# A change to a kernel

A Trainium2 kernel in raw Bass. Each change is traced through the code before it is run; then its result is given, and at the end why.

## The inputs

From the reference program:

~~~python
D_MODEL = 1024
BATCH = 1
SEQ = 512
DEPTH = 1
HEAD_DIM = 64
A_HEADS = 8
A_Q_RANK = 256
A_V_LATENT = 128
IDX_HEADS = 8
IDX_DIM = 64
B_HEADS = 8
D_FF = 2816
MAX_TOPK = 256
Q_BLOCK = 128
ROPE_THETA = 10000.0
EPS = 1e-6
A_WIDTH = A_HEADS * HEAD_DIM
B_WIDTH = B_HEADS * HEAD_DIM
IN_SPLITS = (A_Q_RANK, HEAD_DIM, A_V_LATENT, IDX_DIM, IDX_HEADS,
             B_WIDTH, B_WIDTH, B_WIDTH, D_MODEL, D_MODEL)
IN_COLS = sum(IN_SPLITS)
CHUNK = 64
D_MIX = D_MODEL
M_HEADS = 4
M_WIDTH = D_MIX // 2
M_HEAD_DIM = M_WIDTH // M_HEADS
CONV_WIDTH = 4
A_HEADS_2 = 4
A_WIDTH_2 = D_MIX - M_WIDTH
A_HEAD_DIM = A_WIDTH_2 // A_HEADS_2
A_QK_DIM = A_HEAD_DIM // 2
IN_SIZES = (2 * M_WIDTH, M_WIDTH, M_WIDTH, M_HEADS, M_HEADS, A_WIDTH_2, A_WIDTH_2, A_WIDTH_2)
IN_COLS_2 = sum(IN_SIZES)
IN_SPLITS_2 = tuple(int(s) for s in np.cumsum(IN_SIZES)[:-1])
N_GROUPS = 4
EXPERTS_PER_GROUP = 8
N_EXPERTS = N_GROUPS * EXPERTS_PER_GROUP
TOP_K = 2
D_EXPERT = D_MODEL // 2
def setup_inputs(seed=0):
    out = dict(first_inputs(seed))
    for name, value in second_inputs(seed + 1).items():
        if name != "x":
            out[name + "_2"] = value
    return out
def setup_inputs(seed=0):
    import zlib
    import numpy as np
    out = dict(_drawn_inputs(seed))
    spreads = {}
    factors = {'g_cq': 3.033,
     'g_q_a': 5.344,
     'g_k_a': 6.546,
     'g_ffn2': 3.176,
     'norm1_w_2': 2.833,
     'b_igate_2': 64.0,
     'conv_b_2': 37.592,
     'm_norm_w_2': 40.44,
     'q_norm_w_2': 5.538,
     'k_norm_w_2': 5.764,
     'lambda_k1_2': 64.0,
     'a_norm_w_2': 33.112,
     'b_group_2': 29.056,
     'b_expert_2': 39.336,
     'norm2_w_2': 8.0}
    for name, (base, spread) in spreads.items():
        noise = np.random.default_rng([zlib.crc32(name.encode()), seed]).standard_normal(out[name].shape)
        drawn = base * np.exp(spread * noise) if base else spread * noise
        out[name] = __import__('jax').numpy.asarray(drawn.astype(out[name].dtype))
    for name, factor in factors.items():
        out[name] = (out[name] * factor).astype(out[name].dtype)
    return out
~~~

## The kernel

This version passes the check below. Parts that the changes do not touch are left out, as marked.

~~~python
import collections
import contextlib
import functools
import itertools
import numpy as np
import concourse.bass as bass
from concourse import mybir
F32 = mybir.dt.float32
F32R = mybir.dt.float32r
I32 = mybir.dt.int32
ALU = mybir.AluOpType
ACT = mybir.ActivationFunctionType
# ... lines 13 to 19 left out
NB = 32
BLK = 64
NX = 15
NBIG = 10
BIG = 8192
COLS = {}
def _cols():
    at = 0
# ... lines 28 to 73 left out
        self.t, self.before, self.at = t, before, at
class Ring:
    def __init__(self, tiles):
        self.slots = collections.deque([t, None, n] for n, t in enumerate(tiles))
    def take(self, until):
        t, before, at = self.slots.popleft()
# ... lines 80 to 87 left out
        before, self.until[n] = self.until[n], until
# ... lines 89 to 91 left out
class Counts:
# ... lines 93 to 95 left out
        self.sems, self.n, self.at, self.real, self.engine = {}, {}, {}, False, None
# ... lines 97 to 100 left out
    def did(self, stream, *key, by=1):
        name = stream if by == 16 else self.OWN.get(stream, self.engine)
        n = self.n[name] = self.n.get(name, 0) + by
        if not self.real:
            assert (stream,) + key not in self.at, (stream, key)
            self.at[(stream,) + key] = name, n
        assert self.at[(stream,) + key] == (name, n)
        return self.sem(name), by
    def after(self, stream, *key):
        if not self.real:
            return None, 1
        name, n = self.at[(stream,) + key]
        return self.sem(name), n
class Nothing:
    def then_inc(self, sem, by):
        return self
# ... lines 117 to 119 left out
    def wait_ge(self, sem, value):
        if self.e is not None and self.passed.get(id(sem), 0) < value:
            self.passed[id(sem)] = value
            self.e.wait_ge(sem, value)
# ... lines 124 to 131 left out
    def tensor_tensor(self, *a, **k):
        return self.e.tensor_tensor(*a, **k) if self.e is not None else Nothing()
# ... lines 134 to 151 left out
    def dma_start(self, *a, **k):
        return self.e.dma_start(*a, **k) if self.e is not None else Nothing()
# ... lines 154 to 159 left out
def build(nc, A, out):
    with contextlib.ExitStack() as ctx:
        counts = Counts(nc, ctx)
        did, after = counts.did, counts.after
# ... lines 164 to 172 left out
        def pair(shape, name="t"):
# ... lines 174 to 213 left out
        units = []
        ahead = [AHEAD]
        def unit(parts, k, n, until, whole=False, raw=None):
# ... lines 217 to 229 left out
        def dense(steps, key, parts, K, act, until, ready=None, n=None, raw=None):
# ... lines 231 to 270 left out
        def ffn(gate, up, down, gain, nxt):
# ... lines 272 to 275 left out
            for half in range(2):
                for m in range(11):
                    c0, key = (half * 11 + m) * 128, (gain, half, m)
                    first = half == m == 0
# ... lines 280 to 316 left out
        REG = [(0, 0, 0), (1, 0, 512), (2, 0, 1024), (1, 384, 896)]
        PARTS = ((0, 0, 512), (1, 512, 512), (2, 1024, 256))
        def mixer1():
# ... lines 320 to 443 left out
            def turn_p(p):
                i, _, hh = jobs[2 * p]
# ... lines 446 to 448 left out
            def expand(grp):
                i, g, _ = jobs[4 * grp]
# ... lines 451 to 719 left out
            for m in range(8):
                b = dense(steps, ("wo", m), wcols("w_out", m * 128, 128), 8, mg, ("x", "mix1", m))
                if m == 0:
                    first = steps.pop()
                    continue
                if m == 1:
                    second = steps.pop()
# ... lines 727 to 732 left out
        def mixer2():
# ... lines 734 to 752 left out
            M.raw, cv = sb([128, 515], F32, "raw"), ring(2, [128, 512], "cv")
            M.mq, M.mk = [pair([128, 512], "mq") for _ in range(2)], [pair([128, 512], "mk") for _ in range(2)]
            sos, M.em = ring(2, [128, 512], "so"), sb([128, 512], F32, "em")
            M.sel = sb([128, 4], F32R, "sel")
            assert place[0] <= top_end
# ... lines 758 to 760 left out
            def conv_in(m):
                s = Step("conv_in", m=m, bank=convs[m], y=cv.take(("conv", m)), before=prev[0])
# ... lines 763 to 943 left out
            M.aq.append(pair([128, 512], "aq"))
            M.ak.append(pair([128, 512], "ak"))
            p0, p1 = ring(3, [128, 512], "p0"), ring(2, [128, 512], "p1")
            M.PT = pair([128, 4, 512], "PT")
            M.st = sb([128, 16, 4], F32, "st")
            M.wr = nc.alloc_sbuf_tensor_at("router_weights", [128, 8, 64], F32, offset=x_place + 28672)
            M.fold = nc.alloc_sbuf_tensor_at("router_fold", [128, 36], F32, offset=x_place + 30720)
            probs, outs, M.parts = {}, [0], []
            def add_out(m, half, src, ready):
                if half == 0:
                    b = dense(steps, ("w2o", half, m), wcols("w_out_2", m * 128, 128, 0, 4), 4, src, ("x", "mixh", m), ready)
                else:
                    if m % 4 == 0:
                        M.pair = [unit([(0, wcols("w_out_2", 512 * (m // 4), 512, 4 + 2 * k2, 2))], 2, 512, ("mm", "w2o", 1, m + 3)) for k2 in range(2)]
                    b = banks.take(("x", "mix2", m))
                    add(Step("out_half", key=("w2o", 1, m), unit=M.pair[m % 4 // 2], units=M.pair, m=m, bank=b, ready=ready))
                left.append(Step("add_x", key=(("mixh", "mix2")[half], m), bank=b, m=m, by=None, ready=("mm", "w2o", half, m)))
# ... lines 961 to 1071 left out
            assert outs[0] == 8
            return steps, M
        NGR = 2
        def moe():
# ... lines 1076 to 1078 left out
            M.xt = nc.alloc_sbuf_tensor_at("xt", [128, 4, 1024], F32, offset=M2.ha_place)
            assert M2.ha_end - M2.ha_place == 16384 and M2.ha_place - mark0 == 2 * BIG
            place[0] = M2.ha_end + NBIG * BIG
# ... lines 1082 to 1095 left out
            both = sb([128, 256], F32, "em32")
            M.R["em"], M.R["a32"] = both[:, 0:128].rearrange("p (a n) -> p a n", n=32), both[:, 128:256].rearrange("p (a n) -> p a n", n=32)
            M.R["over"] = both[:, 0:224].rearrange("p (a n) -> p a n", n=7)
            GE = sb([128, 8, 3, NB + NX + 1], F32, "ge")
            M.R["GE"], M.R["ge"], M.R["Br"], M.R["B"] = GE, GE[:, :, 0, :], GE[:, :, 1, 0:NB + NX], GE[:, :, 2, 0:NB + NX]
            M.lgT = M.R["J"][:, :, :].rearrange("p a b -> p (a b)")
            assert place[0] <= rows_at + 4096 * NGR + 4096
# ... lines 1103 to 1113 left out
            add(Step("first", banks=[banks.take(("xT", 0, c)) for c in range(2)]))
            place[0] = x_place
            M.sg, M.hF = [[sb([128, 4 * BLK], F32, name) for _ in range(2)] for name in ("sgT", "hF")]
            M.yo = pair([128, 1024], "yo")
            M.gu = [sb([128, 512], F32, "guS") for _ in range(2)]
            assert place[0] <= x_place + 16384
# ... lines 1120 to 1125 left out
            M.ohr = nc.alloc_sbuf_tensor_at("onehot", [128, 512], F32R, offset=place[0])
            M.oh, M.toks = [sb([128, 512], F32, name) for name in ("oh", "toks")]
            low_end = wH_place + 4096 * NSPLIT
            areas = [(wH_place - 4096 * (NSTAGE - at), until) for _, until, at in stages.slots] + [(wH_place + 4096 * at, until) for _, until, at in highs.slots]
            areas = sorted((at, at + 4096, until) for at, until in areas) + [(place[0], x_place + 49152, ("mm", "aqk", 3, 1))]
            areas += [(mark0, M2.ha_place, ("mm", "w2o", 0, 7)), (M2.ha_end, M2.ha_end + 16384, ("ha", 3)), (M2.ha_end + 16384, M2.ha_end + NBIG * BIG, ("mm", "dval", 3)),
                      (top_end, top_end + 6144, ("mm", "factors"))]
            freed = [("mm", "aqk", 3, 1), ("mm", "dval", 3), ("mm", "w2o", 0, 7), ("ha", 3)] + [("mm", "w2o", 1, m) for m in range(8)] + [("mm", "router"), ("mm", "factors")]
            spots = [low_end - BIG * (k + 1) for k in range((low_end - place[0]) // BIG)] + [mark0, mark0 + BIG] + [M2.ha_end + BIG * k for k in range(NBIG)]
            bigs = []
            for spot in spots:
                over = [until for a, b, until in areas if a < spot + BIG and spot < b]
                bigs.append((max(freed.index(e) for e in over), spot, over))
            bigs.sort()
# ... lines 1140 to 1150 stand in the diff
            xg = {}
            def fetch(n):
                xg[n] = M.xg.take(("mm", "xT", n, 1) if n < NB else ("mm", "xT", n))
                add(Step("fetch", n=n, xg=xg[n]))
            def turn_x(n):
                if n < NB:
                    add(Step("turn_pair", n=n, xg=xg[n], banks=[banks.take(("xT", n, c), at) for c, at in enumerate((2, 4))]))
                else:
                    add(Step("turn_x", n=n, xg=xg[n], bank=banks.take(("xT", n), 2)))
            def of(n, name, c):
                if name == "w_down_2":
                    return A[name][n].rearrange("(p k) n -> p k n", p=128)[:, 2 * c:2 * c + 2, :]
                if n < 2:
                    return A[name][n].rearrange("(k p) n -> p k n", p=128)[:, 4 * c:4 * c + 4, :]
                return A[name][n].rearrange("(c p k) n -> c p k n", c=2, p=128)[c]
            def picked(x, name, c):
                def src(reg):
                    if name == "w_down_2":
                        w = A[name].rearrange("e (p k) n -> e p k n", p=128)[bass.ds(reg, 1), :, 2 * c:2 * c + 2, :]
                    else:
                        w = A[name].rearrange("e (c p k) n -> e c p k n", c=2, p=128)[bass.ds(reg, 1), c]
                    return w.rearrange("e p k n -> (e p) k n")
                return src
# ... lines 1174 to 1176 left out
            def project(n, part):
                if part == 0:
                    gu_banks[n] = banks.take(("gucopy", n), n % 2)
                s = Step("project", n=n, i=part, bank=gu_banks[n])
                s.units = [weights(source(n)(name, part), 4, 512, ("mm", "gu", n, j2, part)) for j2, name in enumerate(("w_gate_2", "w_up_2"))]
                add(s)
            def turn_hid(n):
                add(Step("turn_hid", n=n, bank=banks.take(("mhid", n), 2)))
            def down(n, at=3):
# ... lines 1186 to 1191 stand in the diff
            add(Step("table", bank=ids_bank))
            add(Step("extras"))
            for p in range(1, 1 + NGR):
                fetch(2 * p)
            project(0, 1)
            add(Step("table_shares", bank=banks.take(("rs", 1), 6)))
            HELD = {1: None, 3: None}
            def spread(n, places, held={}):
                uses = [held[i] if i in held else banks.take(("add", n, i), at) for i, at in places]
                add(Step("spread", n=n, places=[(i, use) for (i, _), use in zip(places, uses)]))
# ... lines 1202 to 1204 left out
            for n in range(NB - 2):
# ... lines 1206 to 1228 left out
                down(n)
# ... lines 1230 to 1240 left out
            down(NB - 2)
            down(NB - 1, 0)
            M.main = len(units)
# ... lines 1244 to 1248 left out
            for x in range(NX):
                n, first_unit, first_step = NB + x, len(units), len(steps)
# ... lines 1251 to 1255 left out
                down(n)
# ... lines 1257 to 1259 left out
                for u in units[first_unit:]:
# ... lines 1261 to 1270 left out
        R = M3.R
# ... lines 1272 to 1276 left out
        def store_out(engine, i):
            c, tt = i // 4, i % 4
            engine.wait_ge(*after("add", NB // 2 - 1, i))
            engine.dma_start(out[tt * 128:(tt + 1) * 128, 512 * c:512 * c + 512], xt[:, tt, 512 * c:512 * c + 512]).then_inc(*did("out%d" % (i % 2), i, by=16))
        def pe_program(pe):
# ... lines 1282 to 1285 left out
            def mm3_pair(o, a, b, start, stop):
                for x, y, first, last in ((0, 0, start, False), (0, 1, False, False), (1, 0, False, stop)):
                    for e in range(2):
                        t = pe.matmul(o[e], a[e][x], b[e][y], start=first, stop=last)
                return t
            def both(p, *at):
                return [t[at] for t in p]
            def keep_clock(use, count):
# ... lines 1294 to 1296 left out
                for _ in range(count):
                    pe.matmul(use.t[:, :], rident[:, :], rmats[:, 0:4, :].rearrange("p a b -> p (a b)"), start=True, stop=True, skip_group_check=True)
            def free(use):
                if use.before:
                    pe.wait_ge(*after(*use.before))
            def dense(s):
# ... lines 1303 to 1307 left out
                for k in range(s.K):
# ... lines 1309 to 1312 left out
                    t = mm3(o[:, :], (u.H[:, k, :], u.L[:, k, :]), (s.act[0][:, k, :], s.act[1][:, k, :]), k == 0, k == s.K - 1)
                t.then_inc(*did("mm", *s.key))
            def dense_pair(s):
                for d, k0, k1 in ((0, 0, 7), (1, 0, 7), (0, 7, 8), (1, 7, 8)):
                    g = s.pair[d]
# ... lines 1318 to 1320 left out
                    for k in range(k0, k1):
                        pe.wait_ge(*after("mg", k))
                        t = mm3(g.bank.t[:, :], (g.unit.H[:, k, :], g.unit.L[:, k, :]), (g.act[0][:, k, :], g.act[1][:, k, :]), k == 0, k == g.K - 1)
                    if k1 == 8:
                        t.then_inc(*did("mm", *g.key))
            def down(s):
# ... lines 1327 to 1332 left out
                t.then_inc(*did("mm", "down", *s.key))
# ... lines 1334 to 1365 left out
            def ffn_stage(steps):
                for s in steps:
# ... lines 1368 to 1373 left out
                    elif s.kind == "down":
                        down(s)
# ... lines 1376 to 1378 left out
            def mixer1_stage(steps, M):
                for s in steps:
# ... lines 1381 to 1400 left out
                    elif s.kind == "score":
# ... lines 1402 to 1406 left out
                        mm3_pair([s.banks[e].t[:, 0:W] for e in range(2)], [both(M.qi, slice(64 * e, 64 * e + 64), c, slice(i * 128, (i + 1) * 128)) for e in range(2)],
                                 [both(M.ki, slice(64 * e, 64 * e + 64), slice(0, W)) for e in range(2)], True, True).then_inc(*did("mm", "score", i, n))
                    elif s.kind == "logits":
# ... lines 1410 to 1417 left out
                        mm3_pair([s.banks[e].t[:, 0:W] for e in range(2)], [both(M.qa, slice(64 * e, 64 * e + 64), c, slice(i * 128, (i + 1) * 128)) for e in range(2)],
                                 [both(M.ka, slice(64 * e, 64 * e + 64), slice(0, W)) for e in range(2)], False, True).then_inc(*did("mm", "logits", n))
# ... lines 1420 to 1426 left out
                    elif s.kind == "values":
                        pe.wait_ge(*after("pt", 4 * n + 3))
                        free(s.bank)
                        for q in range(i + 1):
                            t = mm3(s.bank.t[:, :], both(M.va, slice(None), q, slice(None)), both(M.PT, slice(None), q, slice(None), slice(None)), q == 0, q == i)
                        t.then_inc(*did("mm", "values", n))
                    elif s.kind == "expand":
                        keep_clock(s.banks[0], {0: 6}.get(n, 0))
                        pe.wait_ge(*after("ol", n))
                        for c2 in range(2):
                            free(s.banks[c2])
                            mm3(s.banks[c2].t[:, 0:256], both(M.wuv, slice(None), 2 * s.g + c2, slice(None)),
                                both(M.ol, slice(None), slice(256 * c2, 256 * c2 + 256)), True, True).then_inc(*did("mm", "expand", n, c2))
                    elif s.kind == "b1":
# ... lines 1441 to 1443 left out
                        for j in range(4):
                            bk, off, _ = REG[j]
                            z, N = s.z[bk], 512 - 128 * j
                            free(z)
                            mm3(z.t[:, off:off + N], both(M.kb[n % 2], slice(None), slice(128 * j, 128 * j + 128)), both(M.qb, slice(None), slice(128 * j, 512)),
# ... lines 1449 to 1451 left out
                    elif s.kind == "b2":
                        pe.wait_ge(*after("sp", n))
                        for j in range(4):
                            bk, off, _ = REG[j]
# ... lines 1456 to 1462 left out
                    elif s.kind == "b3":
# ... lines 1464 to 1467 left out
                        for j in range(4):
                            o, N = REG[j][2], 512 - 128 * j
                            t = mm3(s.bank.t[:, 128 * j:512], both(M.vb, slice(None), j, slice(c * 128, (c + 1) * 128)),
                                    both(M.SP[n % 2], slice(None), slice(o, o + N)), j == 0, j == 3)
# ... lines 1472 to 1495 left out
            def out_half(s):
                if s.ready and s.m == 0:
                    keep_clock(s.bank, 7)
                pe.wait_ge(*after("w_lo", s.units[1].i))
                free(s.bank)
                at = slice(128 * (s.m % 4), 128 * (s.m % 4) + 128)
                for k in range(4):
                    u = s.units[k // 2]
# ... lines 1504 to 1507 left out
            def mixer2_stage(steps, M):
                for s in steps:
# ... lines 1510 to 1550 left out
                    elif s.kind == "head_scores":
                        k = n % 2
                        pe.wait_ge(*after("conv", 4 + n))
                        for j in range(4):
                            bk, off, _ = REG[j]
                            N = 512 - 128 * j
                            free(s.zs[bk])
                            t = mm3(s.zs[bk].t[:, off:off + N], both(M.mk[k], slice(None), slice(128 * j, 128 * j + 128)),
                                    both(M.mq[k], slice(None), slice(128 * j, 512)), True, True, skip=True)
                        t.then_inc(*did("mm", "mz", n))
                    elif s.kind == "head_values":
# ... lines 1562 to 1570 left out
                        for j in range(4):
                            o, N = REG[j][2], 512 - 128 * j
                            t = mm3(s.bn.t[:, 128 * j:512], both(M.mv, slice(None), j, slice(n * 128, n * 128 + 128)), both(M.S, slice(None), slice(o, o + N)),
# ... lines 1574 to 1583 left out
                    elif s.kind == "dlogits":
# ... lines 1585 to 1590 left out
                        mm3_pair([b.t[:, 0:W] for b in s.banks], [both(M.aq[k], p, slice(128 * i, 128 * i + 128)) for p in po],
                                 [both(M.ak[k], p, slice(0, W)) for p in po], True, False)
# ... lines 1593 to 1600 left out
                    elif s.kind == "dvalues":
# ... lines 1602 to 1605 left out
                        for j in range(4):
                            t = mm3(s.bank.t[:, 128 * j:512], both(M.mv, slice(None), j, slice(n * 128, n * 128 + 128)),
                                    both(M.PT, slice(None), j, slice(128 * j, 512)), j == 0, j == 3)
# ... lines 1609 to 1621 left out
            def expert_steps(steps):
                for s in steps:
# ... lines 1624 to 1634 left out
                    elif s.kind == "project":
# ... lines 1636 to 1638 left out
                        for u in s.units:
                            pe.wait_ge(*after("land%s" % u.raw.at, u.i))
                        for j in range(4):
                            for j2, u in enumerate(s.units):
                                t = pe.matmul(s.bank.t[BLK * j2:BLK * j2 + BLK, :], xF[n % 4][:, 4 * s.i + j, :], u.F[:, j, :],
# ... lines 1644 to 1650 left out
                        for j in range(4):
                            t = pe.transpose(s.bank.t[:, 128 * j:128 * j + 128], cols4[:, :, j], mat("ident"))
                        t.then_inc(*did("mm", "turn_hid", n))
                    elif s.kind == "down":
                        pe.wait_ge(*after("mhid", n))
                        free(s.bank)
                        for j in range(4):
# ... lines 1658 to 1664 stand in the diff
                                          start=j == 0, stop=j == 3).then_inc(*did("mm", "dn", n, j, c))
                    elif s.kind == "lead":
                        c, tt = s.i // 4, s.i % 4
                        pe.wait_ge(*after("add", n - 1, s.i))
                        free(s.bank)
                        pe.matmul(s.bank.t[:, :], mat("ident"), xt[:, tt, 512 * c:512 * c + 512], start=True, stop=False)
                    elif s.kind == "spread":
                        pe.wait_ge(*after("onehot", n))
                        K = 128 if n < NB else BLK
                        for i, use in s.places:
# ... lines 1675 to 1681 left out
                            for part in range(2):
                                t = pe.matmul(use.t[:, :], M3.ohr[0:K, 128 * tt:128 * tt + 128], yo[part][0:K, 512 * c:512 * c + 512],
# ... lines 1684 to 1688 left out
            def moe_stage(steps, M):
                for s in steps:
# ... lines 1691 to 1723 left out
                    elif s.kind == "first":
                        pe.wait_ge(*after("first",))
# ... lines 1726 to 1728 left out
                        for c in range(2):
# ... lines 1730 to 1734 left out
                            t.then_inc(*did("mm", "first", c))
                    elif s.kind == "table":
                        pe.wait_ge(*after("ids_in",))
                        free(s.bank)
                        for k in range(8):
                            t = pe.matmul(s.bank.t[0:BLK, 0:NB + NX], R["J"][:, k, :], R["ge"][:, k, 0:NB + NX], start=k == 0, stop=k == 7)
# ... lines 1741 to 1772 left out
        def act_program(act):
# ... lines 1774 to 1778 left out
            def free(use):
                if use.before:
                    act.wait_ge(*after(*use.before))
            def round_weights(u):
                act.wait_ge(*after("land%d" % u.raw.at, u.i))
                free(u.high)
                act.activation(u.high.t[:, 0:u.size], u.raw.t[0][:, 0:u.size], ACT.Copy).then_inc(*did("w_hi", u.i))
            def weights_to(n):
                while state["unit"] <= min(n, M3.main - 1):
                    if not units[state["unit"]].whole:
                        round_weights(units[state["unit"]])
                    state["unit"] += 1
            def weights_for(u):
                if u.inner:
                    if not u.whole:
# ... lines 1794 to 1849 left out
            def ffn_stage(steps):
                for s in steps:
# ... lines 1852 to 1859 left out
                    elif s.kind == "down":
# ... lines 1861 to 1884 left out
            def mixer1_stage(steps, M):
                for s in steps:
# ... lines 1887 to 1889 left out
                    elif s.kind == "dense_pair":
                        for g in s.pair:
# ... lines 1892 to 1941 left out
                    elif s.kind == "turn_p":
                        for e in range(2):
# ... lines 1944 to 1946 left out
                            src = s.banks[e].t[:, 0:128 * (i + 1)].rearrange("p (s n) -> p s n", n=128)
                            act.activation(M.PT[0][:, 0:i + 1, s.k + e, :], src, ACT.Copy).then_inc(*did("pth", n + e))
# ... lines 1949 to 1984 left out
                    elif s.kind == "b2_exp":
                        act.wait_ge(*after("mm", "b2", n))
                        act.wait_ge(*after("sp", n))
# ... lines 1988 to 2176 left out
            def moe_stage(steps, M):
                for s in steps:
# ... lines 2179 to 2197 left out
                    elif s.kind == "first":
                        for c in range(2):
                            act.wait_ge(*after("mm", "first", c))
# ... lines 2201 to 2236 left out
        def dve_program(dve):
            state = {"unit": 0, "rt": 1}
            def free(use):
                if use.before:
                    dve.wait_ge(*after(*use.before))
            def remainder(u):
                dve.wait_ge(*after("w_hi", u.i))
                dve.tensor_tensor(u.raw.t[1][:, 0:u.size], u.raw.t[0][:, 0:u.size], u.high.t[:, 0:u.size].bitcast(F32), ALU.subtract).then_inc(*did("w_lo", u.i))
# ... lines 2245 to 2270 left out
            def add_x(s):
                key, m = s.key, s.m
                dve.wait_ge(*after(*s.ready))
                if s.by:
                    dve.scalar_tensor_tensor(xT[:, m, :], s.bank.t[:, :], s.by, xT[:, m, :], ALU.mult, ALU.add).then_inc(*did("x", *key))
# ... lines 2276 to 2368 left out
            def mixer1_stage(steps, M):
                for s in steps:
# ... lines 2371 to 2373 left out
                    elif s.kind == "dense_pair":
                        for g in s.pair:
# ... lines 2376 to 2445 left out
                    elif s.kind == "turn_p":
                        for e in range(2):
                            src = s.banks[e].t[:, 0:128 * (i + 1)].rearrange("p (s n) -> p s n", n=128)
                            dve.wait_ge(*after("pth", n + e))
                            low(M.PT[1][:, 0:i + 1, s.k + e, :], src, M.PT[0][:, 0:i + 1, s.k + e, :]).then_inc(*did("pt", n + e))
# ... lines 2451 to 2484 left out
                    elif s.kind == "b1_split":
                        dve.wait_ge(*after("sph", n))
                        low(M.T[n % 2][1][:, :], M.T[n % 2][0][:, :], M.SPH[n % 2][:, :]).then_inc(*did("sp", n))
# ... lines 2488 to 2510 left out
            def mixer2_stage(steps, M):
                for s in steps:
# ... lines 2513 to 2540 left out
                    elif s.kind == "ones_row":
                        dve.memset(M.mr[:, :], 1.0).then_inc(*did("ones_row"))
                        dve.memset(M.raw[:, 0:3], 0.0).then_inc(*did("raw_zero"))
# ... lines 2544 to 2578 left out
                    elif s.kind == "conv_in":
                        x, y = M.raw, s.y.t
# ... lines 2581 to 2583 left out
                        if s.before:
                            dve.wait_ge(*after(*s.before))
# ... lines 2586 to 2662 left out
            def then(ins, *key):
                state["rt"] += 1
                key = key or ("rt", state["rt"])
                ins.then_inc(*did(*key))
                dve.wait_ge(*after(*key))
            def wide(ap, shape, axis=2):
                return ap.unsqueeze(axis).broadcast_to(shape)
            def late(name):
                a, b = LATE[name]
                return lates[:, a:b]
            def router(s, M):
# ... lines 2674 to 2676 left out
                then(dve.tensor_tensor(R["lg"][:, :, :], s.bank.t[:, 0:144].rearrange("p (a n) -> p a n", a=4), wide(rcol[:, :, 0], [128, 4, 36]), ALU.mult), "lg")
                dve.wait_ge(*after("br",))
                then(dve.tensor_tensor(R["lg"][:, :, :], R["lg"][:, :, :], wide(R["br"][:, :], [128, 4, 36], 1), ALU.add))
            def choose(s, M):
                iota, oo, ps = late("iota"), R["oo"], R["ps"]
# ... lines 2682 to 2686 left out
                then(dve.tensor_tensor(R["oh"][:, :, :], G, wide(R["gm"][:, :], [128, 4, 4]), ALU.is_equal))
                then(dve.tensor_tensor(R["oh"][:, :, :], R["oh"][:, :, :], wide(late("first4"), [128, 4, 4], 1), ALU.mult))
                then(dve.tensor_reduce(R["vm"][:, :], R["oh"][:, :, :], AX.X, ALU.max))
                then(dve.tensor_tensor(R["oh"][:, :, :], R["oh"][:, :, :], wide(R["vm"][:, :], [128, 4, 4]), ALU.is_equal))
                then(dve.tensor_scalar(R["oh"][:, :, :], R["oh"][:, :, :], -NEG, NEG, ALU.mult, ALU.add))
                then(dve.tensor_tensor(EM, E4, wide(R["oh"][:, :, :], [128, 4, 4, 8], 3), ALU.add))
# ... lines 2693 to 2705 left out
                then(dve.tensor_tensor(M.oh[:, :].rearrange("p (a n) -> p a n", n=64), wide(R["p1"][:, :, :].rearrange("p a n -> p (a n)"), [128, 8, 64]),
                                       wide(iota, [128, 8, 64], 1), ALU.is_equal), "first")
# ... lines 2708 to 2715 left out
                then(dve.tensor_tensor(R["a4"][:, :, :], G, wide(R["gm"][:, :], [128, 4, 4]), ALU.subtract), "a4")
                then(dve.tensor_tensor(R["v2"][:, :], R["v2"][:, :], R["v1"][:, :], ALU.subtract), "v21")
                then(dve.memset(R["on"][:, :], 1.0))
                then(dve.tensor_tensor(R["m8"][:, :, :], o8, wide(iota[:, 0:32], [128, 8, 32], 1), ALU.mult))
# ... lines 2720 to 2722 left out
                then(dve.tensor_tensor(R["over"][:, :, :], wide(R["ct"][:, :], [128, 32, 7]), wide(iota[:, 1:8], [128, 32, 7], 1), ALU.is_gt))
# ... lines 2724 to 2728 left out
                then(dve.scalar_tensor_tensor(R["a32"][:, :, :], ps[:, :, :], 1.0, wide(R["dx"][:, :], [128, 4, 32], 1), ALU.is_ge, ALU.mult))
                then(dve.tensor_tensor(ps[:, :, :], ps[:, :, :], R["a32"][:, :, :], ALU.add))
                then(dve.tensor_tensor(R["m8"][:, :, :].rearrange("p (q a) n -> p q a n", q=2), oo[:, :, :, :], wide(ps[:, :, :], [128, 2, 4, 32], 1), ALU.mult))
                then(dve.tensor_reduce(R["d8"][:, :], R["m8"][:, :, :], AX.X, ALU.add))
                then(dve.tensor_tensor(R["d8"][:, :], R["d8"][:, :], R["e8"][:, :], ALU.add))
                K = NB + NX
                then(dve.tensor_tensor(R["ge"][:, :, :], wide(R["d8"][:, :], [128, 8, K + 1]), wide(iota[:, 0:K + 1], [128, 8, K + 1], 1), ALU.is_ge))
                then(dve.tensor_reduce(R["c8"][:, :], R["ge"][:, :, :], AX.X, ALU.add))
                then(dve.tensor_tensor(R["j8"][:, :], R["d8"][:, :], R["c8"][:, :], ALU.subtract))
# ... lines 2738 to 2746 stand in the diff
                then(dve.tensor_reduce(R["gw"][:, :], R["a4"][:, :, :], AX.X, ALU.add))
                then(dve.reciprocal(R["gw"][:, :], R["gw"][:, :]))
                dve.wait_ge(*after("v2e",))
                then(dve.tensor_scalar(R["w1"][:, :], R["v2"][:, :], 1.0, None, ALU.add))
                then(dve.reciprocal(R["w1"][:, :], R["w1"][:, :]))
                then(dve.tensor_tensor(R["w1"][:, :], R["w1"][:, :], R["gw"][:, :], ALU.mult))
                then(dve.tensor_tensor(R["w2"][:, :], R["w1"][:, :], R["v2"][:, :], ALU.mult))
            def indices(s, M):
# ... lines 2755 to 2761 left out
                then(dve.tensor_tensor(R["B"][:, :, :], R["Br"][:, :, :], wide(R["w12"][:, :], [128, 8, NB + NX]), ALU.mult), "tables_in")
# ... lines 2763 to 2768 left out
            def extras(M):
                le = M.oh[:, 0:NX * 32].rearrange("p (a b) -> p a b", b=32)
                dve.wait_ge(*after("mm", "first", 1))
                then(dve.tensor_tensor(le, wide(R["cx"][:, :], [128, NX, 32], 1), wide(late("iota")[:, 0:NX], [128, NX, 32]), ALU.is_le))
# ... lines 2773 to 2776 left out
            def expert_steps(steps):
                for s in steps:
# ... lines 2779 to 2788 left out
                    elif s.kind == "turn_x":
# ... lines 2790 to 2792 left out
                        dve.tensor_tensor(xF[n % 4], s.bank.t[:, :].rearrange("p (k n) -> p k n", k=8), wide(gain2[:, :], [128, 8, BLK]), ALU.mult).then_inc(*did("xT", n))
# ... lines 2794 to 2799 left out
                    elif s.kind == "down":
# ... lines 2801 to 2806 left out
                    elif s.kind == "onehot":
                        K, ids = (128, M3.tp[:, n:n + 1]) if n < NB else (BLK, R["tf"][0:BLK, n:n + 1])
# ... lines 2809 to 2813 left out
                        dve.tensor_scalar(M3.ohr[0:K, :], M3.toks[0:K, :], ids, None, ALU.is_equal).then_inc(*did("onehot", n))
# ... lines 2815 to 2872 left out
        def pool_program(pool):
            def ffn_stage(steps):
                for s in steps:
                    if s.kind == "rope_tables":
                        pool.dma_start(posi[:, :], A["positions"].partition_broadcast(128).rearrange("p a n -> p (a n)")).then_inc(*did("pos_in", by=16))
# ... lines 2878 to 2880 left out
            def mixer1_stage(steps, M):
                for s in steps:
                    n = s.n
                    if s.kind == "load_wuv":
                        pool.wait_ge(*after("mm", "down", "g_ffn1", 1, 7))
                        pool.dma_start(M.wuvF[:, :, :], A["w_uv_a"].rearrange("h c d -> c h d")).then_inc(*did("wuv_in", by=16))
                        at = COLS["norm2"][0]
                        for k in range(8):
                            pool.dma_start(gain2[32 * (k % 4):32 * (k % 4) + 32, 4 * (k // 4):4 * (k // 4) + 4],
                                           A["cols"][:, at + k:at + k + 1].rearrange("(l b) o -> l (b o)", b=4), allow_slow_non_contiguous=True).then_inc(*did("gain_in", k, by=16))
                    elif s.kind == "gate":
                        pool.wait_ge(*after("gt", n))
                        pool.dma_start(gate_d[n], s.gt.t[:, :]).then_inc(*did("gst%d" % (n % 2), n, by=16))
                    elif s.kind == "load_gate":
                        pool.wait_ge(*after("gst%d" % (n % 2), n))
                        pool.wait_ge(*after("mm", "logits", 30))
                        if s.sg.before:
                            pool.wait_ge(*after(*s.sg.before))
                        pool.dma_start(s.sg.t[:, :], gate_d[n]).then_inc(*did("sg%d" % s.sg.at, n, by=16))
            def mixer2_stage(steps):
                for s in steps:
                    if s.kind == "load_router":
                        pool.wait_ge(*after("mm", "aqk", 3, 1))
                        pool.dma_start(M2.wr[:, :, :], wcols("w_r", 0, 64)).then_inc(*did("wr_in", by=16))
# ... lines 2905 to 2907 left out
            def expert_steps(steps):
                for s in steps:
                    n, k = s.n, s.n % 2
                    if s.kind == "fetch":
                        K, ids = (128, M3.tok[:, n // 2:n // 2 + 1]) if n < NB else (BLK, M3.tokx[:, n - NB:n - NB + 1])
                        pool.wait_ge(*after("tok" if n < NB else "tokx",))
                        pool.wait_ge(*after("h_rows", 3))
                        if s.xg.before:
                            pool.wait_ge(*after(*s.xg.before))
                        pool.indirect_dma_start(out=s.xg.t[0:K, :], out_offset=None, in_=h_rows[:, :],
                                                in_offset=bass.IndirectOffsetOnAxis(ap=ids, axis=0),
                                                bounds_check=511, oob_is_err=False).then_inc(*did("xg%d" % s.xg.at, n, by=16))
# ... lines 2920 to 2922 left out
            def moe_stage(steps, M):
                late_at = (len(MATS) + len(RMATS)) * 128
                pool.wait_ge(*after("mm", "router"))
                pool.dma_start(M.toks[:, :], A["mats"][:, late_at + NLATE:]).then_inc(*did("toks_in", by=16))
                for s in steps:
                    if s.kind == "store_h":
                        for q in range(2):
                            pool.wait_ge(*after("xt", s.n, q))
                        pool.dma_start(h_rows[s.n * 128:(s.n + 1) * 128, :], xt[:, s.n, :]).then_inc(*did("h_rows", s.n, by=16))
# ... lines 2932 to 2943 left out
                                region(more)
                    pool.passed, counts.engine = seen, "gpsimd_done"
                region(0)
            ffn_stage(ffn1)
            mixer1_stage(mix1, M1)
            ffn_stage(ffn2)
            mixer2_stage(mix2)
            moe_stage(experts, M3)
# ... lines 2952 to 2959 stand in the diff
                if u.raw.before:
                    sp.wait_ge(*after(*u.raw.before))
                for n, (at, src) in enumerate(u.parts):
                    src = src(reg) if callable(src) else src
                    a, b = src.shape[-2], src.shape[-1]
                    last = n == len(u.parts) - 1
                    sp.dma_start(u.raw.t[0][:, at:at + a * b].rearrange("p (a b) -> p a b", a=a), src).then_inc(
                        *did("land%d" % u.raw.at, u.i, *(() if last else ("part", n)), by=16))
            sp.dma_start(cols[:, :], A["cols"]).then_inc(*did("cols_in", by=16))
            for k in range(4):
                sp.dma_start(xT[:, 2 * k:2 * k + 2, :], A["x"][:, 2 * k:2 * k + 2, :]).then_inc(*did("x_in%d" % k, by=16))
                if k == 0:
                    load(units[0])
            nm = len(MATS) * 128
            load(units[1])
            sp.dma_start(mats[:, :, :].rearrange("p a b -> p (a b)"), A["mats"][:, 0:nm]).then_inc(*did("mats_in", by=16))
            load(units[2])
            load(units[3])
            sp.dma_start(rstage[:, :], A["mats"][:, nm:nm + len(RMATS) * 128]).then_inc(*did("rstage", by=16))
            late_at = nm + len(RMATS) * 128
            sp.dma_start(lates[:, :], A["mats"][:, late_at:late_at + NLATE]).then_inc(*did("late_in", by=16))
            small, big = [[u for u in units[4:M3.main] if (u.size > CAP) == k and u not in M1.sooner.values()] for k in (False, True)]
# ... lines 2982 to 2987 left out
            sp.wait_ge(*after("ei",))
            count = sp.value_load(ei[0:1, NX:NX + 1], min_val=0, max_val=NX)
            regs = [sp.value_load(ei[0:1, x:x + 1], min_val=0, max_val=NB - 1) for x in range(NX)]
            def region(x):
                seen = dict(sp.passed)
                with sp.when(count, x):
                    for u in units[M3.main:]:
                        if u.x == x:
                            load(u, regs[x])
                    sp.wait_ge(*after("add", NB + x, 7))
# ... lines 2998 to 3000 left out
                sp.passed = seen
            region(0)
            for i in range(0, 8, 2):
                store_out(sp, i)
            sp.wait_ge(*after("out0", 6))
            sp.wait_ge(*after("out1", 7))
# ... lines 3007 to 3014 left out
        with nc.Block() as block:
            @block.sync
            def _(e):
                run(sp_program, Lane(e), "sync_done")
            @block.tensor
            def _(e):
                run(pe_program, Lane(e), "matmul_done")
            @block.scalar
            def _(e):
                run(act_program, Lane(e), "scalar_done")
            @block.vector
            def _(e):
                run(dve_program, Lane(e), "vector_done")
            @block.gpsimd
            def _(e):
                run(pool_program, Lane(e), "gpsimd_done")
def _layout(inputs):
# ... lines 3032 to 3056 left out
    for k in ("w1_gate", "w1_up", "w1_down", "w2_gate", "w2_up", "w2_down", "w_in", "w_o_a", "w_o_b", "w_out", "w_uq_a",
              "w_q_idx", "w_uv_a", "w_in_2", "w_out_2", "w_gate_2", "w_up_2", "w_down_2"):
# ... lines 3059 to 3077 left out
~~~

## The check

Each version is built for the chip and then run in the instruction-level simulator with its race detector on. The run must end, and the outputs must be finite and agree with the reference within bounds. A version can fail by a data race, a semaphore race, a deadlock, NaN or inf, wrong values, a read of memory that it has not written, or a refusal by the build. The simulator fills memory that was never written with NaN and refuses most reads of bytes that still belong to an earlier tile.

## Change 1, to the kernel above

~~~diff
--- before.py
+++ after.py
@@ -1140,11 +1140,14 @@
             large = Ring([nc.alloc_sbuf_tensor_at(f"large{k}", [128, BIG // 4], F32, offset=spot) for k, (_, spot, _) in enumerate(bigs)])
             for k, (_, _, untils) in enumerate(bigs):
                 large.slots[k][1] = [e for e in dict.fromkeys(untils) if e]
+            spots_at, wholes = [spot for _, spot, _ in bigs], {}
             def weights(src, k, n, until):
                 u = Unit()
                 u.i, u.parts, u.size, u.ahead, u.inner, u.whole = len(units), [(0, src)], k * n, ahead[0], False, True
                 u.raw = large.take([until])
+                u.raw.n = u.raw.at
                 u.raw.at = "B%d" % u.raw.at
+                u.both = u.within = None
                 u.F = u.raw.t[:, :].rearrange("p (k n) -> p k n", k=k)
                 units.append(u)
                 return u
@@ -1186,6 +1189,14 @@
                 s = Step("down", n=n)
                 s.bank = banks.take(("yo", n, 1), at)
                 s.units = [weights(source(n)("w_down_2", c), 2, 1024, ("mm", "dn", n, 2 * c + 1, 1)) for c in range(2)]
+                if n < NB - 1:
+                    first, second = s.units
+                    at = spots_at[first.raw.n]
+                    assert spots_at[second.raw.n] == at + BIG
+                    if at not in wholes:
+                        wholes[at] = nc.alloc_sbuf_tensor_at(f"down{at}", [128, BIG // 2], F32, offset=at)
+                    first.both = wholes[at][:, :].rearrange("p (k n) -> p k n", k=4), A["w_down_2"][n].rearrange("(p k) n -> p k n", p=128), second
+                    second.within = first
                 add(s)
             project(0, 0)
             ids_bank = banks.take(("tokx",), 1)
@@ -1658,7 +1669,7 @@
                             u = s.units[j // 2]
                             if j == 2 and s.inside:
                                 turn_pair(s.inside)
-                            if j % 2 == 0:
+                            if j % 2 == 0 and not u.within:
                                 pe.wait_ge(*after("land%s" % u.raw.at, u.i))
                             for c in range(2):
                                 pe.matmul(s.bank.t[BLK * c:BLK * c + BLK, :], hF[n % 2][:, j * BLK:j * BLK + BLK], u.F[:, j % 2, 512 * c:512 * c + 512],
@@ -2738,9 +2749,9 @@
                 then(dve.tensor_scalar(R["j8"][:, :], R["j8"][:, :], float(BLK), float(BLK), ALU.mult, ALU.add))
                 then(dve.tensor_tensor(R["J"][:, :, :], wide(R["j8"][:, :], [128, 8, 64]), wide(iota, [128, 8, 64], 1), ALU.is_equal))
                 then(dve.tensor_tensor(R["B"][:, :, :], R["ge"][:, :, 0:K], R["ge"][:, :, 1:K + 1], ALU.subtract))
+                then(dve.tensor_tensor(R["ge"][:, :, 0:K], R["B"][:, :, :], wide(late("pair"), [128, 8, K]), ALU.mult), "ids_in")
                 then(dve.tensor_tensor(R["Br"].rearrange("p (q a) n -> p q a n", q=2), R["B"][:, :, :].rearrange("p (q a) n -> p q a n", q=2),
                                        rcol[:, :, 0].unsqueeze(1).unsqueeze(3).broadcast_to([128, 2, 4, K]), ALU.mult))
-                then(dve.tensor_tensor(R["ge"][:, :, 0:K], R["B"][:, :, :], wide(late("pair"), [128, 8, K]), ALU.mult), "ids_in")
                 shares(M)
             def shares(M):
                 dve.wait_ge(*after("a4e",))
@@ -2952,8 +2963,16 @@
         def sp_program(sp):
             def load(u, reg=None):
                 if u.size > CAP:
+                    if u.within:
+                        return
                     for e in u.raw.before:
                         sp.wait_ge(*after(*e))
+                    if u.both:
+                        whole, src, second = u.both
+                        for e in second.raw.before:
+                            sp.wait_ge(*after(*e))
+                        sp.dma_start(whole, src).then_inc(*did("land%s" % u.raw.at, u.i, by=16))
+                        return
                     src = u.parts[0][1]
                     sp.dma_start(u.F, src(reg) if callable(src) else src).then_inc(*did("land%s" % u.raw.at, u.i, by=16))
                     return
~~~

### Trace

1. The hunks in order.
 - Ring `large`: adds `spots_at` (byte offset per slot) and the dictionary `wholes`.
 - `weights`: adds `u.raw.n` (slot number before it becomes "B%d"), `u.both` and `u.within`.
 - `down(n)`, n = 0..30: asserts that its two slots adjoin, makes or reuses a 16384-byte tensor `down{at}`, and links the two units.
 - PE "down": skips the land wait of a unit that has `within`.
 - DVE `choose`: the op that writes `R["ge"]` and signals "ids_in" moves above the op that writes `Br`.
 - SP `load`: returns for a `within` unit. For a `both` unit it waits for both slots' old readers and issues one DMA on the first slot's land semaphore.

2. Are the new attributes present wherever they are read? `load` reads `u.within` and `u.both` only under `u.size > CAP`. `weights` makes sizes 4*512 = 2048 and 2*1024 = 2048. Printed units of the other maker have 8*128 = 1024, 2*512 = 1024 or 4*128 = 512. The value of `CAP` is left out, but the old branch there already did `for e in u.raw.before` and used `u.F`, which suit `weights` units. PE "down" in `expert_steps` takes `s.units` from `weights` only, including `n >= NB`, where both are None. `u.raw.n` is a new attribute on the object whose `t`, `before`, `at` are set in the class before `Ring`; `at` is already reassigned there. Closed.

3. Does the large DMA put the right bytes in the right slot? For `w_down_2` the old source is `A[name][n].rearrange("(p k) n -> p k n", p=128)[:, 2*c:2*c+2, :]`. An expert's matrix is 512 by 1024, so k = 4. The new source is the whole [128, 4, 1024]; the new destination is 4096 floats viewed as "p (k n)" with k = 4. Rows k = 0, 1 fill 2*1024*4 = 8192 bytes = `BIG`, which is the first slot. Rows k = 2, 3 start at +8192, which the assert makes the second slot. PE reads `u.F[:, j % 2, ...]` with `u = s.units[j // 2]`: j = 2 is k = 2, in the second slot at local row 0. The values match. `source(n)` is left out; the split between `of` and `picked(x, ...)` fits `of` for n < NB. The merge stops at n = 30, so the register-picked loads are untouched.

4. Can the assert `spots_at[second.raw.n] == at + BIG` fail? Every printed taker uses `large` in pairs: `project` takes gate and up, `down` takes two. With an even slot count the pairs stay (0,1), (2,3), and so on. `bigs.sort()` orders by release event, then spot. Offsets `M2.ha_end + BIG*k` for k = 2..9 carry the "dval" area: eight consecutive spots. `mark0` and `mark0 + BIG` make two with one event, and k = 0, 1 make two with ("ha", 3). These groups are even and ascending, so pairs inside them adjoin, unless the `top_end` area covers one of those spots and moves it to "factors". The low spots depend on `low_end`, `place[0]` and the stage slots' last users, which are left out, so their count and grouping cannot be formed. This point stays unproved either way: a failing assert would stop the build. Nothing printed shows a pair that breaks it.

5. Does the wide write meet an old reader of the second slot? The old readers of that slot are in `second.raw.before`, and the new code waits on each element before `sp.dma_start(whole, src)`. Those are lists, either `untils` on the first trip or `[until]` afterwards. For a middle trip, the second slot was last used by, say, an up matrix with until ("mm", "gu", n', 1, part). PE signals that after its last read, and PE had waited on that matrix's landing, so both the earlier DMA and the earlier read are ordered before the new write. The order holds by semaphore, as the Trainium skill demands for dependent DMAs.

6. Is the PE read of the second half ordered after the landing? At j = 0 the first unit has `within` None, so PE runs `pe.wait_ge(*after("land%s" % u.raw.at, u.i))`. That DMA increments by 16, and per the Trainium skill the full 16 means that all its data has landed, here both slots' bytes. At j = 2 the wait is skipped, but the same queue has already passed the wait. For n = 31 both waits remain. Closed.

7. Do the semaphore totals still agree? Slot 9, for example, used as a second half, no longer receives 16 for that use. `did` records (name, n) as it goes and `after` looks up the recorded n, so later loads of the slot get lower thresholds on both sides. A missing key would arise only if something waited on the second unit's land; printed consumers are PE "project" (its own units, not `within`) and PE "down" (skipped). `weights_to` skips `whole` units. Slot reuse: the next load of the first slot waits ("mm", "dn", n, 1, 1), and of the second ("mm", "dn", n, 3, 1); both come after the land wait, so two DMAs on one land semaphore are never in flight together.

8. Can the earlier wait on `second.raw.before` make a cycle? SP now waits for the second slot's readers before loading the first half. Those readers are PE steps of an earlier ring turn, or first-trip release events. PE needs the first half only at down(n), after them. A cycle would need a small unit loaded between first and second on which second's release depends. The interleaving of `small` and `big` is left out; paired slots normally carry the same release event, so the wait is normally no later than the first slot's own. Nothing printed shows a cycle.

9. Does the DVE swap change values? `B = ge[0:K] - ge[1:K+1]` comes first. The moved op reads `B` and `late("pair")` and writes `ge[:, :, 0:K]`. The `Br` op reads `B` and `rcol` and writes `Br`. They are independent, since ge, Br and B are planes 0, 1 and 2 of `GE`; the old order also read `B` twice. `then` waits after each op, so a same-engine read after write is covered.

10. Does the earlier "ids_in" release someone who needs `Br`? PE "table" waits "ids_in" and reads `R["J"]` and `R["ge"]`. `J` is written before. While PE reads plane 0, DVE now writes plane 1: interleaved rows, but disjoint bytes, 48 floats per plane and 47 used. `Br` is next used by the printed `B = Br * w12` op, signalled "tables_in", later on DVE. The "table_shares" lines are left out, but its operands come with that later signal. `ge` is not written again in the printed part of `choose`.

11. Is the new DMA legal? It goes from DRAM to SBUF on SP with 128 partitions in dim 0, and one contiguous 16384-byte run per partition on both sides, same dtype. Descriptor counts stay far under the limit that the Trainium skill gives. `wholes` gives each name once per offset, and aliases bytes that the large slots already own, so no space is added.

12. Weighing. The riskiest new access is the PE read of the second slot without its own wait; the first unit's land wait closes it, and the extra `second.raw.before` waits close the overwrite. The remaining doubts are the slot adjacency assert, which would be a build refusal, and then the unseen interleaving on SP. Neither shows a fault in the printed code, so the forecast is a pass.

Verdict before the run: it passes the check (chance of passing: 80 in 100).

### Result

The version read memory that it had not written, or went out of bounds.

~~~text
RuntimeError: Attempt to read data for sbuf tensor large8_288 (id: 245) accessed memory that's potentially conflicting with
  - down112256_298 (line 1197, 
~~~

## Trying a fix

The refused read is of `large8_288` (id 245). The cut message sets against it `down112256_298`, and line 1197 belongs to that tensor: it is the added `wholes[at] = nc.alloc_sbuf_tensor_at(...)`. SP `load` now fills both slots through `whole`, so their bytes pass to `down112256`. PE "down" still reads `u.F`, which `weights` built from `u.raw.t`, here `large8`. That tensor lost the bytes to the merged write. The land wait orders the read but does not change the tensor through which it is made. The line that sets `first.both` gives the DMA a new tensor and leaves the readers on the old one. A repair must make both halves read through the written tensor. Setting `F` in `down(n)` does so for both units. Gate, up and extra loads write and read `u.F` alike.

~~~diff
--- before.py
+++ after.py
@@ -1196,5 +1196,7 @@
                     if at not in wholes:
                         wholes[at] = nc.alloc_sbuf_tensor_at(f"down{at}", [128, BIG // 2], F32, offset=at)
-                    first.both = wholes[at][:, :].rearrange("p (k n) -> p k n", k=4), A["w_down_2"][n].rearrange("(p k) n -> p k n", p=128), second
+                    whole = wholes[at][:, :].rearrange("p (k n) -> p k n", k=4)
+                    first.F, second.F = whole[:, 0:2, :], whole[:, 2:4, :]
+                    first.both = whole, A["w_down_2"][n].rearrange("(p k) n -> p k n", p=128), second
                     second.within = first
                 add(s)
~~~

PE reads rows 0, 1 and 2, 3 of the same `down{at}` tensor that SP wrote, at the same byte addresses, so values, waits and space stay as they were. The remaining risk is the first slot's next load, released at `("mm", "dn", n, 1, 1)`: it claims half of `down{at}` while PE may still read the other half. If ownership goes by bytes this is harmless. A pass is the likelier outcome. Chance of passing: 80 in 100.

The patched version passed the check.

The run confirms that the refusal ends once both halves are read through `down{at}`; the patched version was not run on a chip. The patch only quiets the check: bytes, addresses, waits and the merged load are the same as before, and nothing of the change is given up. The forecast's risk, a load that claims half of `down{at}` while PE may read the other half, brought no refusal in this run. The DVE swap was not tested alone.

## Why change 1 failed

The rule that decides the case is in the stated check: most reads of bytes that still belong to an earlier tile are refused, this matmul's read among them. Before the change the load and the matmul shared one name, since SP ran `sp.dma_start(u.F, ...)` and PE read `u.F`.

A chip sees addresses only: the halves lie at `at` and `at + BIG`, the DMA waits for both slots' old readers, and PE waits for the full 16, which means that the data landed. By the code only the checker objects.

The trace in hindsight. Step 3 stopped too early. It compared bytes only: "j = 2 is k = 2, in the second slot at local row 0. The values match." That is right for addresses, but it left unasked whether a read through `u.F` may follow a write through `down{at}`. Step 11 even recorded that the new tensor "aliases bytes that the large slots already own" and counted it harmless, weighing only space. Step 12 then named the second slot's missing wait as the riskiest access. Its statement that the remaining doubts were adjacency and the unseen interleaving on SP is false: it left out the read through the old tensor, which the printed code shows.

Step 4's doubt about adjacency is settled by the result: the build went through. Step 8's remark that paired slots normally carry the same release event is false after the first trip: `project` gives its two units ("mm", "gu", n, j2, part) with j2 = 0 and 1, and `down` gives ("mm", "dn", n, 1, 1) and ("mm", "dn", n, 3, 1). The merged load can therefore wait longer than the first slot alone would, but the patched version has the same waits and passed, so they make no deadlock.

To carry over. When a change loads through a new tensor laid over existing slots, check that each read of those bytes goes through the name that wrote them; matching addresses and waits do not satisfy this simulator.
